# A change to a kernel

A Trainium2 kernel in raw Bass. Each change is traced through the code before it is run; then its result is given, and at the end why.

## The inputs

From the reference program:

~~~python
D_MODEL = 1024
BATCH = 1
SEQ = 1024
DEPTH = 1
MEM_LEN = 256
SB_HEADS = 8
SB_HEAD_DIM = D_MODEL // 16
SB_WIDTH = SB_HEADS * SB_HEAD_DIM
SB_BLOCK = 128
RET_HEADS = 4
RET_QK_DIM = D_MODEL // 8
RET_V_DIM = 2 * RET_QK_DIM
RET_QK_WIDTH = RET_HEADS * RET_QK_DIM
RET_V_WIDTH = RET_HEADS * RET_V_DIM
RET_CHUNK = 128
ROPE_BASE = 10000.0
N_BRANCHES = 2
OFF_SB_Q = 0
OFF_SB_K = OFF_SB_Q + SB_WIDTH
OFF_SB_V = OFF_SB_K + SB_WIDTH
OFF_RET_Q = OFF_SB_V + SB_WIDTH
OFF_RET_K = OFF_RET_Q + RET_QK_WIDTH
OFF_RET_V = OFF_RET_K + RET_QK_WIDTH
OFF_RET_G = OFF_RET_V + RET_V_WIDTH
OFF_GATE = OFF_RET_G + RET_V_WIDTH
IN_WIDTH = OFF_GATE + N_BRANCHES * D_MODEL
MEM_HEADS = 4
MEM_HEAD_DIM = D_MODEL // MEM_HEADS
FFN_HIDDEN = -(-8 * D_MODEL // (3 * 256)) * 256
DN_ALPHA = (2.0 * DEPTH) ** 0.25
DN_BETA = (8.0 * DEPTH) ** -0.25
LN_EPS = 1e-5
kernel_name = "hybrid_stickbreak_retention_deepnorm"
_drawn_inputs = setup_inputs
def setup_inputs(seed: int = 0) -> dict:
    key = jax.random.key(seed)
    ks = jax.random.split(key, 24)
    nrm = lambda k, shape: jax.random.normal(k, shape, jnp.float32)
    def dense(k, fan_in, fan_out, scale=1.0):
        return nrm(k, (DEPTH, fan_in, fan_out)) * (fan_in ** -0.5) * scale
    gain = lambda k: 1.0 + 0.02 * nrm(k, (DEPTH, D_MODEL))
    bias = lambda k, n: 0.02 * nrm(k, (DEPTH, n))
    col_scale = jnp.concatenate([
        jnp.ones((OFF_SB_V,), jnp.float32),
        jnp.full((SB_WIDTH,), DN_BETA, jnp.float32),
        jnp.ones((2 * RET_QK_WIDTH,), jnp.float32),
        jnp.full((RET_V_WIDTH,), DN_BETA, jnp.float32),
        jnp.ones((RET_V_WIDTH + N_BRANCHES * D_MODEL,), jnp.float32)])
    mem_kv_scale = jnp.concatenate([jnp.ones((D_MODEL,), jnp.float32),
                                    jnp.full((D_MODEL,), DN_BETA, jnp.float32)])
    return {
        "x": nrm(ks[0], (BATCH, SEQ, D_MODEL)),
        "mem": nrm(ks[1], (BATCH, MEM_LEN, D_MODEL)),
        "w_in": dense(ks[2], D_MODEL, IN_WIDTH) * col_scale,
        "b_gate": bias(ks[3], N_BRANCHES * D_MODEL),
        "w_sb_o": dense(ks[4], SB_WIDTH, D_MODEL),
        "w_ret_o": dense(ks[5], RET_V_WIDTH, D_MODEL),
        "w_mix_o": dense(ks[6], D_MODEL, D_MODEL, DN_BETA),
        "ln1_g": gain(ks[7]),
        "ln1_b": bias(ks[8], D_MODEL),
        "w_mem_q": dense(ks[9], D_MODEL, D_MODEL),
        "w_mem_kv": dense(ks[10], D_MODEL, 2 * D_MODEL) * mem_kv_scale,
        "w_mem_o": dense(ks[11], D_MODEL, D_MODEL, DN_BETA),
        "ln2_g": gain(ks[12]),
        "ln2_b": bias(ks[13], D_MODEL),
        "w_ffn_in": dense(ks[14], D_MODEL, 2 * FFN_HIDDEN, DN_BETA),
        "w_ffn_out": dense(ks[15], FFN_HIDDEN, D_MODEL, DN_BETA),
        "ln3_g": gain(ks[16]),
        "ln3_b": bias(ks[17], D_MODEL),
    }
def setup_inputs(seed=0):
    import zlib
    import numpy as np
    out = dict(_drawn_inputs(seed))
    spreads = {}
    factors = {'b_gate': 38.346,
     'ln1_g': 7.769,
     'ln1_b': 8.092,
     'ln2_g': 7.929,
     'ln2_b': 7.542,
     'ln3_g': 8.162,
     'ln3_b': 8.212}
    for name, (base, spread) in spreads.items():
        noise = np.random.default_rng([zlib.crc32(name.encode()), seed]).standard_normal(out[name].shape)
        drawn = base * np.exp(spread * noise) if base else spread * noise
        out[name] = __import__('jax').numpy.asarray(drawn.astype(out[name].dtype))
    for name, factor in factors.items():
        out[name] = (out[name] * factor).astype(out[name].dtype)
    return out
~~~

## The kernel

This version passes the check below. Parts that the changes do not touch are left out, as marked.

~~~python
from contextlib import ExitStack
import numpy as np
import concourse.bass as bass
from concourse import mybir
ALU = mybir.AluOpType
ACT = mybir.ActivationFunctionType
F32 = mybir.dt.float32
F32R = mybir.dt.float32r
AX_X = mybir.AxisListType.X
P = 128
D = 1024
SEQ = 1024
HALF = 512
KT = D // P
MEM = 256
# ... lines 16 to 18 left out
RET_HEADS, RET_QK, RET_V = 4, 128, 256
RET_WIDTH = RET_HEADS * RET_V
MEM_HEADS, MEM_DIM = 4, 256
# ... lines 22 to 24 left out
ALPHA = 2.0 ** 0.25
EPS = 1e-5
# ... lines 27 to 30 left out
BLK_GATE_SB, BLK_GATE_RET = 36, 44
CH_RET, CH_GRET, CH_SB, CH_GSB, CH_MIX, CH_MEM, CH_MO, CH_FFN = 0, 24, 40, 56, 64, 72, 96, 104
U_RET, U_GRET, U_SB, U_GSB, U_MIX, U_MEM, U_MO, U_FFN = 0, 40, 56, 136, 148, 156, 180, 188
# ... lines 34 to 39 stand in the diff
        def sem(name):
            return ctx.enter_context(nc.semaphore(name))
        def sb(stack, name, shape, dt=F32):
            return stack.enter_context(nc.sbuf_tensor(name, shape, dt))
        x_hi = sb(ctx, "x_hi", [P, KT, SEQ], F32R)
        x_lo = sb(ctx, "x_lo", [P, KT, SEQ], F32R)
        acc = sb(ctx, "acc", [P, KT, SEQ])
# ... lines 47 to 49 left out
        par = sb(ctx, "par", [P, 64])
# ... lines 51 to 53 left out
        ln_ones = sb(ctx, "ln_ones", [P, P], F32R)
# ... lines 55 to 70 left out
        with ExitStack() as st:
# ... lines 72 to 84 left out
            with ExitStack() as s2:
                sbo_hi, sbo_lo = sb(s2, "sbo_hi", [P, 4, SEQ], F32R), sb(s2, "sbo_lo", [P, 4, SEQ], F32R)
                gate_sb = sb(s2, "gate_sb", [P, 2, SEQ])
# ... lines 88 to 96 stand in the diff
            y_out = sb(st, "y_out", [P, KT, SEQ])
        with ExitStack() as st:
            mem_raw = sb(st, "mem_raw", [P, KT, MEM])
            mem_hi, mem_lo = sb(st, "mem_hi", [P, KT, MEM], F32R), sb(st, "mem_lo", [P, KT, MEM], F32R)
            mk_hi, mk_lo = sb(st, "mk_hi", [P, 2, MEM], F32R), sb(st, "mk_lo", [P, 2, MEM], F32R)
            mv_T = sb(st, "mv_T", [P, 2, MEM])
# ... lines 103 to 110 stand in the diff
                pT_hi = [sb(s2, f"pT_hi{hf}", [P, 2, HALF], F32R) for hf in range(2)]
                pT_lo = [sb(s2, f"pT_lo{hf}", [P, 2, HALF], F32R) for hf in range(2)]
                neg_max, row_sum, inv_sum = ([sb(s2, f"{n}{hf}", [P, 4]) for hf in range(2)]
                                             for n in ("neg_max", "row_sum", "inv_sum"))
        unit = ctx.enter_context(nc.psum_tensor("unit", [P, 2, SEQ], F32))
        aux = ctx.enter_context(nc.psum_tensor("aux", [P, 4, HALF], F32))
        w_loaded = [sem(f"w_loaded{s}") for s in range(2)]
        w_hi_done, w_split, chunk_started = sem("w_hi_done"), sem("w_split"), sem("chunk_started")
# ... lines 119 to 122 left out
        unit_ready = sem("unit_ready")
        unit_drained = [sem(f"unit_drained{s}") for s in range(2)]
# ... lines 125 to 137 left out
        sqkv_hi, stick_scanned, w_ready, wt_ready, wt_hi, wt_split, sbo_ready, sbo_stored = (
            sem(n) for n in ("sqkv_hi", "stick_scanned", "w_ready", "wt_ready", "wt_hi", "wt_split",
                             "sbo_ready", "sbo_stored"))
        sbo_hi_done, sbo_split, branch_summed = sem("sbo_hi_done"), sem("sbo_split"), sem("branch_summed")
        mem_loaded, mem_hi_done, mem_split = sem("mem_loaded"), sem("mem_hi_done"), sem("mem_split")
        mkq_hi, s_ready, max_ready, neg_ready, exp_done, inv_ready, prob_ready = (
# ... lines 144 to 157 stand in the diff
        def _(sp):
            sp.dma_start(ident[:], consts[0]).then_inc(consts_loaded, 16)
            sp.dma_start(causal[:], consts[1]).then_inc(consts_loaded, 16)
            sp.dma_start(par[:], params).then_inc(consts_loaded, 16)
# ... lines 162 to 168 left out
            for s in range(2):
                sp.dma_start(w_raw[:, s, :], stream8[s]).then_inc(w_loaded[s], 16)
            stream(stream8, 2, 2, 140, 8 * P)
# ... lines 172 to 181 stand in the diff
                with pool.Fori(0, count // 2) as i:
                    for s in range(2):
                        c = i * 2 + (chunk + s)
                        pool.wait_ge(w_loaded[s], i * 16 + (chunk // 2 + 1) * 16)
                        pool.wait_ge(chunk_started, c)
                        pool.tensor_tensor(w_hi[s][:, 0:width], w_raw[:, s, 0:width], one[:].to_broadcast([P, width]),
                                           ALU.mult).then_inc(w_hi_done, 1)
                        pool.wait_ge(w_hi_done, c + 1)
                        pool.tensor_tensor(w_lo[s][:, 0:width], w_raw[:, s, 0:width], f32(w_hi[s][:, 0:width]),
                                           ALU.subtract).then_inc(w_split, 1)
            pool.memset(one[:], 1.0).then_inc(one_ready, 1)
            pool.wait_ge(one_ready, 1)
            for s in range(2):
# ... lines 195 to 198 left out
                pool.tensor_tensor(w_lo[s][:], w_raw[:, s, :], f32(w_hi[s][:]), ALU.subtract).then_inc(w_split, 1)
            def single(c):
                s = c % 2
                pool.wait_ge(w_loaded[s], (c // 2 + 1) * 16)
                pool.wait_ge(chunk_started, c)
                pool.tensor_tensor(w_hi[s][:], w_raw[:, s, :], one[:].to_broadcast([P, D]), ALU.mult
# ... lines 205 to 227 stand in the diff
                pe.matmul(out, l_hi, r_lo, start=start, stop=False, skip_group_check=True)
                pe.matmul(out, l_hi, r_hi, start=False, stop=False, skip_group_check=True)
                return pe.matmul(out, l_lo, r_hi, start=False, stop=stop, skip_group_check=True)
# ... lines 231 to 242 stand in the diff
                    for j, (out, cols) in enumerate(outs):
# ... lines 244 to 250 stand in the diff
                        last = pe.matmul(out, w_lo[s][:, wk], hi[:, k, cols], start=False, stop=(k == kts - 1),
                                         skip_group_check=True)
                return last
            def halves(u):
                return [(u[:, h * HALF:(h + 1) * HALF], slice(h * HALF, (h + 1) * HALF)) for h in range(2)]
# ... lines 256 to 395 left out
            with pe.Fori(0, 2) as i:
                for c in range(2):
                    u = free_unit(U_GSB, GU, i, c)
                    project(i * 4 + (CH_GSB + c), c, halves(u), x_hi, x_lo).then_inc(unit_ready, 1)
                for c in range(2):
                    for j in range(2):
# ... lines 402 to 442 stand in the diff
                        t = pe.transpose(aux[:, mt, dt * P:(dt + 1) * P], mv_T[:, dt, mt * P:(mt + 1) * P], ident[:])
                t.then_inc(turn_ready, 1)
            def mem_head(h, more):
# ... lines 446 to 486 left out
                if more:
                    mem_chunk(h + 1, 3, u, 1).then_inc(unit_ready, 1)
                values(1, 3 if more else 1)
                if more:
                    mem_queries(h + 1, 4, free_unit(base, XU, h, 4))
# ... lines 492 to 516 stand in the diff
                chunk, first = chunk + 8, first + 8
        @block.scalar
        def _(act):
# ... lines 520 to 556 left out
                def deviation(hf):
                    act.wait_ge(norm_ready, h * 2 + (hf + 1))
                    act.wait_ge(r_rstd_ready, h * 2 + hf)
                    act.activation(r_mean2[:], aux[:, 2, :], ACT.Square).then_inc(r_mean_sq, 1)
                    act.wait_ge(r_var, h * 2 + (hf + 1))
                    act.activation(r_mean2[:], r_rstd[:], ACT.Sqrt).then_inc(r_std, 1)
# ... lines 563 to 590 left out
            with act.Fori(0, SB_PAIRS // 2) as i:
                for pp in range(2):
# ... lines 593 to 618 left out
                    for s in range(19):
# ... lines 620 to 631 left out
                        for hf, k in gate_pieces(s - 1):
                            if k == KT - 1:
                                act.wait_ge(gate_half_ready, count(2, hf + 1))
                                act.activation(early_gate[:, bass.ds(i * 2 + pp, 1), hf * HALF:(hf + 1) * HALF
                                                          ].rearrange("p a t -> p (a t)"), aux[:, 3, :], ACT.Sigmoid,
                                               bias=par[:, bass.ds(i * 4 + (50 + pp), 1)]).then_inc(gate_half_made, 1)
# ... lines 638 to 640 left out
            with act.Fori(0, 2) as i:
                for j in range(2):
                    act.wait_ge(unit_ready, i * GU + (U_GSB + j + 1))
                    act.wait_ge(branch_summed, i * 4)
                    act.activation(gate_sb[:, j, :], unit[:, j, :], ACT.Sigmoid,
                                   bias=par[:, bass.ds(i * 4 + (48 + j), 1)]).then_inc(unit_drained[j], 1)
            def split_a(m, before, value):
# ... lines 648 to 695 stand in the diff
                act.wait_ge(unit_ready, h * XU + k)
                act.activation(mk_hi[:], mem_unit(0), ACT.Copy, scale=MEM_DIM ** -0.5).then_inc(mkq_hi, 1)
            def mem_values(h, k, s):
                act.wait_ge(unit_ready, h * XU + k)
                act.activation(mv_T[:], mem_unit(s), ACT.Copy).then_inc(unit_drained[s], 1)
# ... lines 701 to 707 stand in the diff
            def mem_head(h, more):
                base = U_MEM + 5
                def exponent(hf):
# ... lines 711 to 731 left out
                store(0, 1 if more else 0)
                if more:
                    mem_values(h, base + 2, 0)
# ... lines 735 to 748 stand in the diff
                with act.Fori(0, kts) as j:
                    act.wait_ge(unit_ready, j * 2 + (first + 1))
                    act.activation(silu_h[:], unit[:, 0, :], ACT.Silu).then_inc(unit_drained[0], 1)
                    act.wait_ge(unit_drained[1], j + (first // 2 + 1))
                    act.activation(a_hi[:, bass.ds(j, 1), :].rearrange("p a t -> p (a t)"), hidden[:], ACT.Copy
# ... lines 754 to 760 stand in the diff
            dve.memset(f32(ret_ones[:]), 1.0 / RET_V).then_inc(consts_ready, 1)
            dve.memset(f32(ln_ones[:]), 1.0 / D)
            dve.wait_ge(consts_loaded, 48)
# ... lines 764 to 894 left out
            with dve.Fori(0, 2) as i:
                for g in range(2):
                    for j in range(2):
# ... lines 898 to 907 left out
                        dve.tensor_tensor(r, r, gate, ALU.add).then_inc(branch_summed, 1)
            def split_a(m):
                for k in range(KT):
                    dve.wait_ge(m.a_hi, k + 1)
# ... lines 912 to 966 stand in the diff
                                  ALU.subtract).then_inc(mem_split, 4)
            def keys(h):
                dve.wait_ge(mkq_hi, h * 3 + 1)
                dve.scalar_tensor_tensor(out=mk_lo[:], in0=unit[:, 0, :].rearrange("p (a t) -> p a t", a=2)[:, :, 0:MEM],
                                         scalar=MEM_DIM ** -0.5, in1=f32(mk_hi[:]), op0=ALU.mult, op1=ALU.subtract
                                         ).then_inc(unit_drained[0], 1)
            def queries_and_v(h):
                dve.wait_ge(mkq_hi, h * 3 + 2)
                dve.tensor_tensor(mq_lo[:, 0, :], unit[:, 0, :], f32(mq_hi[:, 0, :]), ALU.subtract
                                  ).then_inc(unit_drained[0], 1)
                dve.wait_ge(turn_hi, h * 3 + 1)
                dve.tensor_tensor(mv_lo[:], aux[:, 0:2, 0:MEM_DIM], f32(mv_hi[:]), ALU.subtract).then_inc(turn_split, 1)
                dve.wait_ge(mkq_hi, h * 3 + 3)
                dve.tensor_tensor(mq_lo[:, 1, :], unit[:, 1, :], f32(mq_hi[:, 1, :]), ALU.subtract
                                  ).then_inc(unit_drained[1], 1)
            def mem_head(h, more):
# ... lines 983 to 1007 left out
                probabilities(1)
                split_p(0)
# ... lines 1010 to 1023 stand in the diff
                with dve.Fori(0, kts) as j:
                    dve.wait_ge(unit_ready, j * 2 + (first + 2))
                    dve.wait_ge(unit_drained[0], j + (first // 2 + 1))
                    dve.wait_ge(hid_lo, j + tiles)
                    dve.tensor_tensor(hidden[:], unit[:, 1, :], silu_h[:], ALU.mult).then_inc(unit_drained[1], 1)
                    dve.wait_ge(hid_hi, j + (tiles + 1))
                    dve.tensor_tensor(a_lo[:, bass.ds(j, 1), :].rearrange("p a t -> p (a t)"), hidden[:],
                                      f32(a_hi[:, bass.ds(j, 1), :].rearrange("p a t -> p (a t)")), ALU.subtract
                                      ).then_inc(hid_lo, 1)
# ... lines 1033 to 1039 stand in the diff
    q0 = max(hf * HALF, kb * P)
    return hf, kb, q0, (hf + 1) * HALF - q0
def stick_step(s):
# ... lines 1043 to 1050 left out
def weight_streams(w_in, w_sb_o, w_ret_o, w_mix_o, w_mem_q, w_mem_kv, w_mem_o, w_ffn_in, w_ffn_out):
    win, kv, q = blocks_of(w_in), blocks_of(w_mem_kv), blocks_of(w_mem_q)
    ret_o, sb_o, ffn_in, ffn_out = blocks_of(w_ret_o), blocks_of(w_sb_o), blocks_of(w_ffn_in), blocks_of(w_ffn_out)
    eight, seven = [], []
# ... lines 1055 to 1061 left out
        eight += [win[BLK_SB_Q + p], win[BLK_SB_V + p], win[BLK_SB_K + p], win[gate]]
    for n in range(0, KT, 4):
        eight += [win[BLK_GATE_SB + n], win[BLK_GATE_SB + n + 1],
# ... lines 1065 to 1071 stand in the diff
        for j in range(j0, j0 + kts):
            eight += [ffn_in[j], ffn_in[FFN_TILES + j]]
        (eight if kts == 8 else seven).extend(ffn_out[n][:, j0:j0 + kts] for n in range(KT))
# ... lines 1075 to 1077 left out
def rope_tables():
    half = RET_QK // 2
# ... lines 1080 to 1096 left out
    eight, seven = weight_streams(*(np.asarray(w)[0] for w in (
        w_in, w_sb_o, w_ret_o, w_mix_o, w_mem_q, w_mem_kv, w_mem_o, w_ffn_in, w_ffn_out)))
# ... lines 1099 to 1111 left out
    args.append(nc.dram_tensor("outT", (D, SEQ), F32, kind="ExternalOutput").ap())
# ... lines 1113 to 1115 left out
~~~

## The check

Each version is built for the chip and then run in the instruction-level simulator with its race detector on. The run must end, and the outputs must be finite and agree with the reference within bounds. A version can fail by a data race, a semaphore race, a deadlock, NaN or inf, wrong values, a read of memory that it has not written, or a refusal by the build. The simulator fills memory that was never written with NaN and refuses most reads of bytes that still belong to an earlier tile.

## Change 1, to the kernel above

~~~diff
--- before.py
+++ after.py
@@ -34,6 +34,8 @@
 RU, SU, GU, XU = 10, 20, 6, 6
 def f32(ap):
     return ap.bitcast(F32)
+def half(hf):
+    return slice(hf * HALF, (hf + 1) * HALF)
 def layer_program(nc, xT, memT, stream8, stream7, params, rope, consts, outT):
     ctx = ExitStack()
     with ctx:
@@ -88,9 +90,10 @@
         with ExitStack() as st:
             a_hi, a_lo = sb(st, "a_hi", [P, KT, SEQ], F32R), sb(st, "a_lo", [P, KT, SEQ], F32R)
             with ExitStack() as s2:
-                st_hi, st_lo = sb(s2, "st_hi", [P, HALF], F32R), sb(s2, "st_lo", [P, HALF], F32R)
-                sqr = sb(s2, "sqr", [P, HALF])
-                sqr_hi, sqr_lo = sb(s2, "sqr_hi", [P, HALF], F32R), sb(s2, "sqr_lo", [P, HALF], F32R)
+                st_hi, st_lo, sqr_hi, sqr_lo = ([sb(s2, f"{n}{hf}", [P, HALF], F32R) for hf in range(2)]
+                                                for n in ("st_hi", "st_lo", "sqr_hi", "sqr_lo"))
+                sqr = [sb(s2, f"sqr{hf}", [P, HALF]) for hf in range(2)]
+            with ExitStack() as s2:
                 silu_h = sb(s2, "silu_h", [P, SEQ])
                 hidden = sb(s2, "hidden", [P, SEQ])
         with ExitStack() as st:
@@ -103,8 +106,8 @@
             mv_hi, mv_lo = sb(st, "mv_hi", [P, 2, MEM_DIM], F32R), sb(st, "mv_lo", [P, 2, MEM_DIM], F32R)
             with ExitStack() as s2:
                 ln_mean2, ln_rstd = sb(s2, "ln_mean2", [P, SEQ]), sb(s2, "ln_rstd", [P, SEQ])
-                ln_t = sb(s2, "ln_t", [P, 2, SEQ])
-                ln_x = sb(s2, "ln_x", [P, 2, SEQ])
+                ln_t = sb(s2, "ln_t", [P, 4, HALF])
+                ln_x = sb(s2, "ln_x", [P, 4, HALF])
             with ExitStack() as s2:
                 mq_hi, mq_lo = sb(s2, "mq_hi", [P, 2, SEQ], F32R), sb(s2, "mq_lo", [P, 2, SEQ], F32R)
                 prob = [sb(s2, f"prob{hf}", [P, 4, MEM]) for hf in range(2)]
@@ -144,14 +147,16 @@
             sem(n) for n in ("mkq_hi", "s_ready", "max_ready", "neg_ready", "exp_done", "inv_ready", "prob_ready"))
         turn_ready, turn_hi, turn_split = sem("turn_ready"), sem("turn_hi"), sem("turn_split")
         silu_read, hid_hi, hid_lo = sem("silu_read"), sem("hid_hi"), sem("hid_lo")
-        y_ready, out_stored = sem("y_ready"), sem("out_stored")
+        scaled_odd, y_ready, out_stored = sem("scaled_odd"), sem("y_ready"), sem("out_stored")
         class Norm:
             def __init__(self, tag):
-                (self.a_hi, self.a_split, self.summed, self.stat_hi, self.stat_sq, self.sqr_hi, self.stat_split, self.sums_taken,
-                 self.mean_sq, self.var, self.std, self.rstd, self.centered, self.scaled, self.affine, self.hi,
-                 self.done) = (sem(f"{tag}_{n}") for n in (
-                     "a_hi", "a_split", "summed", "stat_hi", "stat_sq", "sqr_hi", "stat_split", "sums_taken", "mean_sq", "var",
-                     "std", "rstd", "centered", "scaled", "affine", "hi", "done"))
+                (self.a_hi, self.a_split, self.summed, self.first_half, self.added, self.last_summed, self.stat_hi,
+                 self.stat_sq, self.sqr_hi, self.stat_split, self.sums_taken, self.mean_sq, self.var, self.std,
+                 self.rstd, self.centered, self.scaled, self.affine, self.hi, self.done) = (
+                    sem(f"{tag}_{n}") for n in (
+                        "a_hi", "a_split", "summed", "first_half", "added", "last_summed", "stat_hi", "stat_sq",
+                        "sqr_hi", "stat_split", "sums_taken", "mean_sq", "var", "std", "rstd", "centered", "scaled",
+                        "affine", "hi", "done"))
         n1, n2, n3 = Norm("n1"), Norm("n2"), Norm("n3")
         block = ctx.enter_context(nc.Block())
         @block.sync
@@ -172,10 +177,11 @@
             stream(stream7, 0, 142, 8, 7 * P)
             stream(stream8, 142, 150, 14, 8 * P)
             stream(stream7, 8, 164, 8, 7 * P)
-            for k in range(KT):
-                sp.wait_ge(y_ready, k + 1)
-                sp.dma_start(outT[k * P:(k + 1) * P, :], y_out[:, k, :]).then_inc(out_stored, 16)
-            sp.wait_ge(out_stored, 16 * KT)
+            for q in range(2 * KT):
+                hf, k = divmod(q, KT)
+                sp.wait_ge(y_ready, q + 1)
+                sp.dma_start(outT[k * P:(k + 1) * P, half(hf)], y_out[:, k, half(hf)]).then_inc(out_stored, 16)
+            sp.wait_ge(out_stored, 16 * 2 * KT)
         @block.gpsimd
         def _(pool):
             def split(chunk, count, width):
@@ -205,23 +211,30 @@
                                    ).then_inc(w_hi_done, 1)
                 pool.wait_ge(w_hi_done, c + 1)
                 pool.tensor_tensor(w_lo[s][:], w_raw[:, s, :], f32(w_hi[s][:]), ALU.subtract).then_inc(w_split, 1)
-            def normed_lo(m):
-                for k in range(KT):
-                    pool.wait_ge(m.hi, k + 1)
-                    pool.tensor_tensor(x_lo[:, k, :], ln_x[:, k % 2, :], f32(x_hi[:, k, :]), ALU.subtract
+            def normed_lo(m, qs):
+                for q in qs:
+                    hf, k = divmod(q, KT)
+                    pool.wait_ge(m.hi, q + 1)
+                    pool.tensor_tensor(x_lo[:, k, half(hf)], ln_x[:, q % 4, :], f32(x_hi[:, k, half(hf)]), ALU.subtract
                                        ).then_inc(m.done, 1)
-            split(2, CH_MEM + 2, 8 * P)
-            single(CH_MEM + 4)
-            normed_lo(n1)
-            single(CH_MEM + 5)
-            split(CH_MEM + 6, CH_FFN - CH_MEM - 6, 8 * P)
-            single(CH_FFN)
-            normed_lo(n2)
-            single(CH_FFN + 1)
+            split(2, CH_MEM, 8 * P)
+            normed_lo(n1, range(3))
+            single(CH_MEM + 2)
+            normed_lo(n1, range(3, KT))
+            single(CH_MEM + 3)
+            normed_lo(n1, range(KT, 2 * KT))
+            split(CH_MEM + 4, CH_FFN + 2 - CH_MEM - 4, 8 * P)
+            normed_lo(n2, range(2 * KT))
             split(CH_FFN + 2, 142 - CH_FFN - 2, 8 * P)
             split(142, 8, 7 * P)
             split(150, 14, 8 * P)
             split(164, 8, 7 * P)
+            for q in range(1, 2 * KT, 2):
+                hf = q // KT
+                pool.wait_ge(n3.centered, q + 1)
+                pool.wait_ge(n3.rstd, hf + 1)
+                pool.tensor_tensor(ln_t[:, q % 4, :], ln_t[:, q % 4, :], ln_rstd[:, half(hf)], ALU.mult
+                                   ).then_inc(scaled_odd, 1)
         @block.tensor
         def _(pe):
             def triple(out, l_hi, l_lo, r_hi, r_lo, start, stop):
@@ -231,12 +244,12 @@
             def free_unit(first, per, i, k):
                 pe.wait_ge(unit_drained[k % 2], i * (per // 2) + (first // 2 + k // 2))
                 return unit[:, k % 2, :]
-            def project(chunk, s, outs, hi, lo, kts=KT, w0=0, arrived=None, mid=None):
+            def project(chunk, s, outs, hi, lo, kts=KT, w0=0, arrived=None, before=0, mid=None, begins=True):
                 pe.wait_ge(w_split, chunk + 1)
                 last = None
                 for k in range(kts):
                     if arrived:
-                        pe.wait_ge(arrived, k + 1)
+                        pe.wait_ge(arrived, before + k + 1)
                     if mid and k == kts // 2:
                         mid()
                     wk = slice((w0 + k) * P, (w0 + k + 1) * P)
@@ -244,7 +257,7 @@
                         first = k == 0
                         x = pe.matmul(out, w_hi[s][:, wk], lo[:, k, cols], start=first, stop=False,
                                       skip_group_check=True)
-                        if k == 0 and j == 0 and w0 == 0:
+                        if k == 0 and j == 0 and w0 == 0 and begins:
                             x.then_inc(chunk_started, 1)
                         pe.matmul(out, w_hi[s][:, wk], hi[:, k, cols], start=False, stop=False,
                                   skip_group_check=True)
@@ -402,41 +415,62 @@
                         u = free_unit(U_GSB, GU, i, 2 + 2 * c + j)
                         project(i * 4 + (CH_GSB + 2 + c), c, halves(u), sbo_hi, sbo_lo, kts=4, w0=4 * j,
                                 arrived=sbo_split).then_inc(unit_ready, 1)
-            def residual(m, chunk, first, kts, arrived, stats):
-                def sums(count, half, n0, n7):
+            def residual(m, chunk, first, kts, arrived, stats, next_chunk=False):
+                def sums(count, hf, n0, n7, counts_chunk=False):
                     pe.wait_ge(m.stat_split, count)
                     for b, (hi, lo) in enumerate(((st_hi, st_lo), (sqr_hi, sqr_lo))):
-                        pe.matmul(aux[:, 2 * b + half, :], ln_ones[:], lo[:], start=n0, stop=False,
-                                  skip_group_check=True)
-                        x = pe.matmul(aux[:, 2 * b + half, :], ln_ones[:], hi[:], start=False, stop=n7,
+                        x = pe.matmul(aux[:, 2 * b + hf, :], ln_ones[:], lo[hf][:], start=n0, stop=False,
+                                      skip_group_check=True)
+                        if counts_chunk and b == 0:
+                            x.then_inc(chunk_started, 1)
+                        x = pe.matmul(aux[:, 2 * b + hf, :], ln_ones[:], hi[hf][:], start=False, stop=n7,
                                       skip_group_check=True)
                     x.then_inc(m.sums_taken, 1)
-                def body(i, is_first):
-                    for j in range(2):
-                        mid = None
-                        if stats and (j or not is_first):
-                            def mid(j=j):
-                                sums(i * 4 + (1 if j else -1), 0, bool(is_first and j), False)
-                        u = free_unit(first, 2, i, j)
-                        last = project(i * 2 + (chunk + j), j, halves(u), a_hi, a_lo, kts=kts, arrived=arrived, mid=mid)
-                        last.then_inc(unit_ready, 1)
-                        if mid:
-                            sums(i * 4 + (2 if j else 0), 1, bool(is_first and j), False)
+                def block(i, j, is_first=False):
+                    mid = None
+                    if stats and (j or not is_first):
+                        def mid():
+                            sums(i * 4 + (1 if j else -1), 0, is_first, False)
+                    u = free_unit(first, 2, i, j)
+                    last = project(i * 2 + (chunk + j), j, halves(u), a_hi, a_lo, kts=kts, arrived=arrived, mid=mid)
+                    last.then_inc(unit_ready, 1)
+                    if mid:
+                        sums(i * 4 + (2 if j else 0), 1, is_first, False)
                 if not stats:
                     with pe.Fori(0, 4) as i:
-                        body(i, False)
+                        for j in range(2):
+                            block(i, j)
                     return
-                body(0, True)
-                with pe.Fori(1, 4) as i:
-                    body(i, False)
-                sums(15, 0, False, True)
+                for j in range(2):
+                    block(0, j, True)
+                with pe.Fori(1, 3) as i:
+                    for j in range(2):
+                        block(i, j)
+                block(3, 0)
+                halves_u = halves(free_unit(first, 2, 3, 1))
+                project(chunk + 7, 1, halves_u[0:1], a_hi, a_lo, kts=kts, mid=lambda: sums(13, 0, False, False)
+                        ).then_inc(m.first_half, 1)
+                project(chunk + 7, 1, halves_u[1:2], a_hi, a_lo, kts=kts, mid=lambda: sums(14, 1, False, False),
+                        begins=False).then_inc(unit_ready, 1)
+                sums(15, 0, False, True, counts_chunk=next_chunk)
                 sums(16, 1, False, True)
-            residual(n1, CH_MIX, U_MIX, KT, n1.a_split, True)
-            def mem_chunk(h, c, u, j):
+            residual(n1, CH_MIX, U_MIX, KT, n1.a_split, True, next_chunk=True)
+            def mem_chunk(h, c, u, j, begins=True):
                 return project(h * 6 + (CH_MEM + c), c % 2, [(u[:, j * HALF:j * HALF + MEM], slice(0, MEM))],
-                               mem_hi, mem_lo)
-            def mem_queries(h, c, u, arrived=None):
-                project(h * 6 + (CH_MEM + c), c % 2, halves(u), x_hi, x_lo, arrived=arrived).then_inc(unit_ready, 1)
+                               mem_hi, mem_lo, begins=begins)
+            def mem_queries(h, c, u):
+                project(h * 6 + (CH_MEM + c), c % 2, halves(u), x_hi, x_lo).then_inc(unit_ready, 1)
+            def as_normed(m, chunk, first, begins=True):
+                for hf in range(2):
+                    for c in range(2):
+                        k = (first + c) % 2
+                        if hf == 0:
+                            pe.wait_ge(unit_drained[k], (first + c) // 2)
+                        x = project(chunk + c, c, [(unit[:, k, half(hf)], half(hf))], x_hi, x_lo,
+                                    arrived=m.done if c == 0 else None, before=hf * KT,
+                                    begins=hf == 0 and (c == 1 or begins))
+                        if hf:
+                            x.then_inc(unit_ready, 1)
             def turn_mem_v():
                 for dt in range(2):
                     for mt in range(2):
@@ -492,25 +526,27 @@
                     turn_mem_v()
                     mem_queries(h + 1, 5, free_unit(base, XU, h, 5))
             pe.wait_ge(mem_split, KT)
-            for k in range(2):
-                u = free_unit(U_MEM, XU, 0, k)
-                mem_chunk(0, 2 * k, u, 0)
-                mem_chunk(0, 2 * k + 1, u, 1).then_inc(unit_ready, 1)
-            mem_queries(0, 4, free_unit(U_MEM, XU, 0, 2), n1.done)
-            pe.wait_ge(unit_drained[1], U_MEM // 2 + 1)
+            u = free_unit(U_MEM, XU, 0, 0)
+            mem_chunk(0, 0, u, 0, begins=False)
+            mem_chunk(0, 1, u, 1).then_inc(unit_ready, 1)
+            as_normed(n1, CH_MEM + 2, U_MEM + 1)
+            u = free_unit(U_MEM, XU, 0, 3)
+            mem_chunk(0, 4, u, 0)
+            mem_chunk(0, 5, u, 1).then_inc(unit_ready, 1)
+            pe.wait_ge(unit_drained[1], U_MEM // 2 + 2)
             turn_mem_v()
-            mem_queries(0, 5, free_unit(U_MEM, XU, 0, 3))
             with pe.Fori(0, MEM_HEADS - 1) as h:
                 mem_head(h, True)
             mem_head(MEM_HEADS - 1, False)
-            residual(n2, CH_MO, U_MO, KT, n2.a_split, True)
+            residual(n2, CH_MO, U_MO, KT, n2.a_split, True, next_chunk=True)
             chunk, first, tiles = CH_FFN, U_FFN, 0
             for part, kts in enumerate(FFN_PARTS):
-                with pe.Fori(0, kts) as j:
+                if part == 0:
+                    as_normed(n2, chunk, first, begins=False)
+                with pe.Fori(0 if part else 1, kts) as j:
                     for g in range(2):
                         u = free_unit(first, 2, j, g)
-                        project(j * 2 + (chunk + g), g, halves(u), x_hi, x_lo,
-                                arrived=n2.done if part == 0 and g == 0 else None).then_inc(unit_ready, 1)
+                        project(j * 2 + (chunk + g), g, halves(u), x_hi, x_lo).then_inc(unit_ready, 1)
                 chunk, first, tiles = chunk + 2 * kts, first + 2 * kts, tiles + kts
                 pe.wait_ge(hid_lo, tiles)
                 residual(n3, chunk, first, kts, None, part == 2)
@@ -648,48 +684,75 @@
                 for k in range(KT):
                     act.wait_ge(before, value(k))
                     act.activation(a_hi[:, k, :], acc[:, k, :], ACT.Copy).then_inc(m.a_hi, 1)
-            def statistics(m, first, by_drain):
-                with act.Fori(0, KT // 2) as i:
+            def statistics(m, first, by_drain, between=None):
+                def half_block(i, j, hf):
+                    r = acc[:, bass.ds(i * 2 + j, 1), half(hf)].rearrange("p a t -> p (a t)") if not isinstance(i, int) else \
+                        acc[:, 6 + j, half(hf)]
+                    act.wait_ge(m.sums_taken, i * 4 + 2 * j)
+                    act.activation(st_hi[hf][:], r, ACT.Copy).then_inc(m.stat_hi, 1)
+                    act.activation(sqr[hf][:], r, ACT.Square).then_inc(m.stat_sq, 1)
+                def block(i, j):
+                    if by_drain:
+                        act.wait_ge(unit_drained[j], i + (first // 2 + 1))
+                    else:
+                        act.wait_ge(m.summed, i * 2 + (j + 1))
+                    for hf in range(2):
+                        half_block(i, j, hf)
+                def mean_square(hf):
+                    act.wait_ge(m.sums_taken, 2 * KT - 1 + hf)
+                    act.activation(ln_mean2[:, half(hf)], aux[:, hf, :], ACT.Square).then_inc(m.mean_sq, 1)
+                def root(hf):
+                    act.wait_ge(m.var, hf + 1)
+                    act.activation(ln_mean2[:, half(hf)], ln_rstd[:, half(hf)], ACT.Sqrt).then_inc(m.std, 1)
+                with act.Fori(0, KT // 2 - 1) as i:
                     for j in range(2):
-                        if by_drain:
-                            act.wait_ge(unit_drained[j], i + (first // 2 + 1))
+                        block(i, j)
+                block(3, 0)
+                act.wait_ge(m.last_summed, 1)
+                half_block(3, 1, 0)
+                if between:
+                    between[0]()
+                mean_square(0)
+                if by_drain:
+                    act.wait_ge(unit_drained[1], first // 2 + 4)
+                else:
+                    act.wait_ge(m.last_summed, 2)
+                half_block(3, 1, 1)
+                root(0)
+                mean_square(1)
+                if between:
+                    between[1]()
+                root(1)
+            def layer_norm(m, which, between=None):
+                for q in range(2 * KT):
+                    hf, k = divmod(q, KT)
+                    if between and q in between:
+                        between[q]()
+                    g, b = par[:, 16 * which + k:16 * which + k + 1], par[:, 16 * which + 8 + k:16 * which + 9 + k]
+                    if which == 2:
+                        if q % 2:
+                            act.wait_ge(scaled_odd, q // 2 + 1)
                         else:
-                            act.wait_ge(m.summed, i * 2 + (j + 1))
-                        for hf in range(2):
-                            r = acc[:, bass.ds(i * 2 + j, 1), hf * HALF:(hf + 1) * HALF].rearrange("p a t -> p (a t)")
-                            act.wait_ge(m.sums_taken, i * 4 + (2 * j + hf))
-                            act.activation(st_hi[:], r, ACT.Copy).then_inc(m.stat_hi, 1)
-                            act.activation(sqr[:], r, ACT.Square).then_inc(m.stat_sq, 1)
-            def deviation_ln(m):
-                act.wait_ge(m.sums_taken, 2 * KT)
-                act.activation(ln_mean2[:], aux[:, 0:2, :].rearrange("p b t -> p (b t)"), ACT.Square
-                               ).then_inc(m.mean_sq, 1)
-                act.wait_ge(m.var, 1)
-                act.activation(ln_mean2[:], ln_rstd[:], ACT.Sqrt).then_inc(m.std, 1)
-            def layer_norm(m, which, between=None):
-                for k in range(KT):
-                    if between and k in between:
-                        between[k]()
-                    g, b = par[:, 16 * which + k:16 * which + k + 1], par[:, 16 * which + 8 + k:16 * which + 9 + k]
-                    act.wait_ge(m.scaled, k + 1)
-                    if which == 2:
-                        act.activation(y_out[:, k, :], ln_t[:, k % 2, :], ACT.Identity, scale=g, bias=b
+                            act.wait_ge(m.scaled, q // 2 + 1)
+                        act.activation(y_out[:, k, half(hf)], ln_t[:, q % 4, :], ACT.Identity, scale=g, bias=b
                                        ).then_inc(y_ready, 1)
                         continue
-                    if k >= 2:
-                        act.wait_ge(m.done, k - 1)
-                    act.activation(ln_x[:, k % 2, :], ln_t[:, k % 2, :], ACT.Identity, scale=g, bias=b
+                    act.wait_ge(m.scaled, q + 1)
+                    if q >= 4:
+                        act.wait_ge(m.done, q - 3)
+                    act.activation(ln_x[:, q % 4, :], ln_t[:, q % 4, :], ACT.Identity, scale=g, bias=b
                                    ).then_inc(m.affine, 1)
-                    act.wait_ge(m.affine, k + 1)
-                    act.activation(x_hi[:, k, :], ln_x[:, k % 2, :], ACT.Copy).then_inc(m.hi, 1)
+                    act.wait_ge(m.affine, q + 1)
+                    act.activation(x_hi[:, k, half(hf)], ln_x[:, q % 4, :], ACT.Copy).then_inc(m.hi, 1)
             split_a(n1, branch_summed, lambda k: k + 1)
-            statistics(n1, U_MIX, False)
-            act.wait_ge(unit_ready, U_MIX + KT)
-            act.dma_start(mem_raw[:], memT.rearrange("(a p) t -> p a t", p=P)).then_inc(mem_loaded, 16)
-            deviation_ln(n1)
-            act.wait_ge(mem_loaded, 16)
-            for k in range(0, KT, 4):
-                act.activation(mem_hi[:, k:k + 4, :], mem_raw[:, k:k + 4, :], ACT.Copy).then_inc(mem_hi_done, 4)
+            def load_memory():
+                act.wait_ge(unit_ready, U_MIX + KT)
+                act.dma_start(mem_raw[:], memT.rearrange("(a p) t -> p a t", p=P)).then_inc(mem_loaded, 16)
+            def split_memory():
+                act.wait_ge(mem_loaded, 16)
+                for k in range(0, KT, 4):
+                    act.activation(mem_hi[:, k:k + 4, :], mem_raw[:, k:k + 4, :], ACT.Copy).then_inc(mem_hi_done, 4)
+            statistics(n1, U_MIX, False, (load_memory, split_memory))
             def mem_unit(s):
                 return unit[:, s, :].rearrange("p (a t) -> p a t", a=2)[:, :, 0:MEM]
             def keys(h, k):
@@ -701,7 +764,7 @@
             def queries_and_v(h, k):
                 act.wait_ge(unit_ready, h * XU + k)
                 act.activation(mq_hi[:, 0, :], unit[:, 0, :], ACT.Copy).then_inc(mkq_hi, 1)
-                act.wait_ge(turn_ready, h * 3 + (1 if k == U_MEM + 3 else 4))
+                act.wait_ge(turn_ready, h * 3 + 4)
                 act.activation(mv_hi[:], aux[:, 0:2, 0:MEM_DIM], ACT.Copy).then_inc(turn_hi, 1)
                 act.wait_ge(unit_ready, h * XU + (k + 1))
                 act.activation(mq_hi[:, 1, :], unit[:, 1, :], ACT.Copy).then_inc(mkq_hi, 1)
@@ -735,14 +798,18 @@
                 store(1, 3 if more else 1)
                 if more:
                     queries_and_v(h, base + 4)
-            layer_norm(n1, 0, {3: lambda: keys(0, U_MEM + 1), 6: lambda: mem_values(0, U_MEM + 2, 1)})
-            queries_and_v(0, U_MEM + 3)
+            layer_norm(n1, 0, {6: lambda: keys(0, U_MEM + 1)})
+            for k in range(2):
+                act.wait_ge(unit_ready, U_MEM + k + 2)
+                act.activation(mq_hi[:, k, :], unit[:, 1 - k, :], ACT.Copy).then_inc(mkq_hi, 1)
+            mem_values(0, U_MEM + 4, 1)
+            act.wait_ge(turn_ready, 1)
+            act.activation(mv_hi[:], aux[:, 0:2, 0:MEM_DIM], ACT.Copy).then_inc(turn_hi, 1)
             with act.Fori(0, MEM_HEADS - 1) as h:
                 mem_head(h, True)
             mem_head(MEM_HEADS - 1, False)
             split_a(n2, unit_drained[1], lambda k: U_MO // 2)
             statistics(n2, U_MO, False)
-            deviation_ln(n2)
             layer_norm(n2, 1)
             first, tiles = U_FFN, 0
             for part, kts in enumerate(FFN_PARTS):
@@ -754,7 +821,6 @@
                                    ).then_inc(hid_hi, 1)
                 first, tiles = first + 2 * kts + 8, tiles + kts
             statistics(n3, first - 8, True)
-            deviation_ln(n3)
             layer_norm(n3, 2)
         @block.vector
         def _(dve):
@@ -912,55 +978,87 @@
                     dve.tensor_tensor(a_lo[:, k, :], acc[:, k, :], f32(a_hi[:, k, :]), ALU.subtract
                                       ).then_inc(m.a_split, 1)
             def residual(m, first, add_x, stats):
-                with dve.Fori(0, 4) as i:
+                def stat_split(r, hf, c):
+                    dve.wait_ge(m.stat_sq, c)
+                    dve.tensor_tensor(st_lo[hf][:], r, f32(st_hi[hf][:]), ALU.subtract)
+                    dve.tensor_copy(sqr_hi[hf][:], sqr[hf][:]).then_inc(m.sqr_hi, 1)
+                    dve.wait_ge(m.sqr_hi, c)
+                    dve.tensor_tensor(sqr_lo[hf][:], sqr[hf][:], f32(sqr_hi[hf][:]), ALU.subtract
+                                      ).then_inc(m.stat_split, 1)
+                def block(i, j):
+                    r, xh, xl = (t[:, bass.ds(i * 2 + j, 1), :].rearrange("p a t -> p (a t)") if not isinstance(i, int)
+                                 else t[:, 2 * i + j, :] for t in (acc, x_hi, x_lo))
+                    dve.wait_ge(unit_ready, i * 2 + (first + j + 1))
+                    if add_x:
+                        dve.scalar_tensor_tensor(out=r, in0=f32(xh), scalar=ALPHA, in1=unit[:, j, :], op0=ALU.mult,
+                                                 op1=ALU.add).then_inc(unit_drained[j], 1)
+                        dve.wait_ge(unit_drained[j], i + (first // 2 + 1))
+                        dve.scalar_tensor_tensor(out=r, in0=f32(xl), scalar=ALPHA, in1=r, op0=ALU.mult, op1=ALU.add
+                                                 ).then_inc(m.summed, 1)
+                    else:
+                        dve.tensor_tensor(r, r, unit[:, j, :], ALU.add).then_inc(unit_drained[j], 1)
+                    if stats:
+                        for hf in range(2):
+                            stat_split(r[:, half(hf)], hf, i * 4 + (2 * j + hf + 1))
+                def variance(hf):
+                    dve.wait_ge(m.mean_sq, hf + 1)
+                    dve.scalar_tensor_tensor(out=ln_rstd[:, half(hf)], in0=aux[:, 2 + hf, :], scalar=EPS,
+                                             in1=ln_mean2[:, half(hf)], op0=ALU.add, op1=ALU.subtract
+                                             ).then_inc(m.var, 1)
+                if not stats:
+                    with dve.Fori(0, 4) as i:
+                        for j in range(2):
+                            block(i, j)
+                    return
+                with dve.Fori(0, 3) as i:
                     for j in range(2):
-                        n = i * 2 + j
-                        r = acc[:, bass.ds(n, 1), :].rearrange("p a t -> p (a t)")
-                        dve.wait_ge(unit_ready, i * 2 + (first + j + 1))
-                        if add_x:
-                            xh = f32(x_hi[:, bass.ds(n, 1), :].rearrange("p a t -> p (a t)"))
-                            xl = f32(x_lo[:, bass.ds(n, 1), :].rearrange("p a t -> p (a t)"))
-                            dve.scalar_tensor_tensor(out=r, in0=xh, scalar=ALPHA, in1=unit[:, j, :], op0=ALU.mult,
-                                                     op1=ALU.add).then_inc(unit_drained[j], 1)
-                            dve.wait_ge(unit_drained[j], i + (first // 2 + 1))
-                            dve.scalar_tensor_tensor(out=r, in0=xl, scalar=ALPHA, in1=r, op0=ALU.mult, op1=ALU.add
-                                                     ).then_inc(m.summed, 1)
+                        block(i, j)
+                block(3, 0)
+                for hf in range(2):
+                    r, u = acc[:, 7, half(hf)], unit[:, 1, half(hf)]
+                    if hf:
+                        dve.wait_ge(unit_ready, first + KT)
+                    else:
+                        dve.wait_ge(m.first_half, 1)
+                    if add_x:
+                        x = dve.scalar_tensor_tensor(out=r, in0=f32(x_hi[:, 7, half(hf)]), scalar=ALPHA, in1=u,
+                                                     op0=ALU.mult, op1=ALU.add)
+                        if hf:
+                            x.then_inc(unit_drained[1], 1)
+                            dve.wait_ge(unit_drained[1], first // 2 + 4)
                         else:
-                            dve.tensor_tensor(r, r, unit[:, j, :], ALU.add).then_inc(unit_drained[j], 1)
-                        if not stats:
-                            continue
-                        for hf in range(2):
-                            c = i * 4 + (2 * j + hf + 1)
-                            dve.wait_ge(m.stat_sq, c)
-                            dve.tensor_tensor(st_lo[:], r[:, hf * HALF:(hf + 1) * HALF], f32(st_hi[:]), ALU.subtract)
-                            dve.tensor_copy(sqr_hi[:], sqr[:]).then_inc(m.sqr_hi, 1)
-                            dve.wait_ge(m.sqr_hi, c)
-                            dve.tensor_tensor(sqr_lo[:], sqr[:], f32(sqr_hi[:]), ALU.subtract).then_inc(m.stat_split, 1)
-            def center(m, k):
-                dve.tensor_tensor(ln_t[:, k % 2, :], acc[:, k, :], aux[:, 0:2, :].rearrange("p b t -> p (b t)"),
-                                  ALU.subtract).then_inc(m.centered, 1)
-            def deviation(m):
-                dve.wait_ge(m.mean_sq, 1)
-                dve.scalar_tensor_tensor(out=ln_rstd[:], in0=aux[:, 2:4, :].rearrange("p b t -> p (b t)"), scalar=EPS,
-                                         in1=ln_mean2[:], op0=ALU.add, op1=ALU.subtract).then_inc(m.var, 1)
-                center(m, 0)
-                center(m, 1)
-                dve.wait_ge(m.std, 1)
-                dve.reciprocal(ln_rstd[:], ln_mean2[:]).then_inc(m.rstd, 1)
-                dve.wait_ge(m.rstd, 1)
+                            x.then_inc(m.added, 1)
+                            dve.wait_ge(m.added, 1)
+                        dve.scalar_tensor_tensor(out=r, in0=f32(x_lo[:, 7, half(hf)]), scalar=ALPHA, in1=r,
+                                                 op0=ALU.mult, op1=ALU.add).then_inc(m.last_summed, 1)
+                    else:
+                        dve.tensor_tensor(r, r, u, ALU.add).then_inc(unit_drained[1] if hf else m.last_summed, 1)
+                    if hf:
+                        variance(0)
+                    stat_split(r, hf, 15 + hf)
+                deviation(m, 0)
+                variance(1)
+            def deviation(m, hf):
+                dve.wait_ge(m.std, hf + 1)
+                dve.reciprocal(ln_rstd[:, half(hf)], ln_mean2[:, half(hf)]).then_inc(m.rstd, 1)
             def layer_norm(m, last, between=None):
-                for k in range(KT):
-                    if between and k in between:
-                        between[k]()
-                    t = ln_t[:, k % 2, :]
-                    if k >= 2:
-                        dve.wait_ge(y_ready if last else m.affine, k - 1)
-                        center(m, k)
-                    dve.wait_ge(m.centered, k + 1)
-                    dve.tensor_tensor(t, t, ln_rstd[:], ALU.mult).then_inc(m.scaled, 1)
+                for q in range(2 * KT):
+                    hf, k = divmod(q, KT)
+                    if between and q in between:
+                        between[q]()
+                    if q == KT:
+                        deviation(m, 1)
+                    t = ln_t[:, q % 4, :]
+                    if q >= 4:
+                        dve.wait_ge(y_ready if last else m.affine, q - 3)
+                    dve.tensor_tensor(t, acc[:, k, half(hf)], aux[:, hf, :], ALU.subtract).then_inc(m.centered, 1)
+                    if last and q % 2:
+                        continue
+                    dve.wait_ge(m.centered, q + 1)
+                    dve.wait_ge(m.rstd, hf + 1)
+                    dve.tensor_tensor(t, t, ln_rstd[:, half(hf)], ALU.mult).then_inc(m.scaled, 1)
             split_a(n1)
             residual(n1, U_MIX, True, True)
-            deviation(n1)
             for k in range(0, KT, 4):
                 dve.wait_ge(mem_hi_done, k + 4)
                 dve.tensor_tensor(mem_lo[:, k:k + 4, :], mem_raw[:, k:k + 4, :], f32(mem_hi[:, k:k + 4, :]),
@@ -1010,14 +1108,18 @@
                 split_p(1)
                 if more:
                     queries_and_v(h + 1)
-            layer_norm(n1, False, {4: lambda: keys(0)})
-            queries_and_v(0)
+            layer_norm(n1, False, {7: lambda: keys(0)})
+            for k in range(2):
+                dve.wait_ge(mkq_hi, k + 2)
+                dve.tensor_tensor(mq_lo[:, k, :], unit[:, 1 - k, :], f32(mq_hi[:, k, :]), ALU.subtract
+                                  ).then_inc(unit_drained[1 - k], 1)
+            dve.wait_ge(turn_hi, 1)
+            dve.tensor_tensor(mv_lo[:], aux[:, 0:2, 0:MEM_DIM], f32(mv_hi[:]), ALU.subtract).then_inc(turn_split, 1)
             with dve.Fori(0, MEM_HEADS - 1) as h:
                 mem_head(h, True)
             mem_head(MEM_HEADS - 1, False)
             split_a(n2)
             residual(n2, U_MO, True, True)
-            deviation(n2)
             layer_norm(n2, False)
             first, tiles = U_FFN, 0
             for part, kts in enumerate(FFN_PARTS):
@@ -1033,7 +1135,6 @@
                 first, tiles = first + 2 * kts, tiles + kts
                 residual(n3, first, part == 0, part == 2)
                 first += 8
-            deviation(n3)
             layer_norm(n3, True)
 def ret_tile(t):
     hf, kb = (0, t) if t < 4 else (1, t - 4)
@@ -1065,7 +1166,9 @@
                   np.concatenate([sb_o[n], sb_o[n + 1]], 1), np.concatenate([sb_o[n + 2], sb_o[n + 3]], 1)]
     eight += list(blocks_of(w_mix_o))
     for h in range(MEM_HEADS):
-        eight += [kv[2 * h], kv[2 * h + 1], kv[KT + 2 * h], kv[KT + 2 * h + 1], q[2 * h], q[2 * h + 1]]
+        k_h, v_h, q_h = kv[2 * h:2 * h + 2], kv[KT + 2 * h:KT + 2 * h + 2], q[2 * h:2 * h + 2]
+        for w in (k_h, v_h, q_h) if h else (k_h, q_h, v_h):
+            eight += list(w)
     eight += list(blocks_of(w_mem_o))
     j0 = 0
     for kts in FFN_PARTS:
~~~

### Trace

1. Hunks in diff order.
 - A `half(hf)` slice helper is added.
 - Statistics buffers become pairs. `silu_h` and `hidden` move to their own stack, overlapping the pairs.
 - `ln_t` and `ln_x` become four half-width slots of the same size.
 - New semaphores: `scaled_odd`, and per norm `first_half`, `added`, `last_summed`.
 - The output is stored in 16 half tiles.
 - Pool: `normed_lo` works by half tile, its splits are reordered, and n3's odd scalings move there.
 - PE: `project` gains `before` and `begins`. `residual` halves its last block. `as_normed` is new, and the order of head 0 changes.
 - ACT and DVE: statistics, deviation and layer norm go by half.
 - Host: head 0's weights are ordered k, q, v.

2. Space. x_hi, x_lo and acc take 98304 bytes. The weight slots (w_raw, w_hi, w_lo, by their use) take 24576. a_hi and a_lo take 65536, and ten statistics buffers take 20480. That is 208896. `par` adds 256, and the [P, P] constants (ident, causal, `ln_ones`) about 1536, giving about 210700 against about 208 KiB. The printed part fits. Lines 47-70 are left out, so the exact total cannot be formed.

3. Overlaid buffers. Within the a_hi/a_lo stack, the mem stack holds 34 KiB. `ln_mean2`/`ln_rstd` then lie at 34-42 KiB, `ln_t` at 42-50 and `ln_x` at 50-58, all over `a_lo`. Does ACT write `ln_mean2` while PE reads `a_lo`? `mean_square(0)` waits `sums_taken` 15, raised by a matmul after the last projection. The Trainium skill's TensorE page says MATMULs start and complete in program order, so this closes. `y_out` covers `a_hi` and is written later still.

4. Statistics pairs. For block n, half hf, ACT waits `sums_taken >= 2n`. The previous reader of `st_hi[hf]` is sum 2n-1+hf, which is at most 2n. For n=0 the wait is 0; for n=3 it is 6, covering sums 5 and 6; for n=7 it is 14, covering 13 and 14. PE takes sum 14 in the middle of the second half of chunk 7, from `stat_split` 14, made by block n=6. No cycle.

5. Last block. `first_half` lets DVE read `unit[:, 1, half(0)]` while PE writes `half(1)`. A row of 1024 fp32 is two banks, so the banks differ. DVE does half 0, split 15, half 1's sum, then `variance(0)`. That needs `mean_sq` 1, hence sum 15, hence split 15, already issued. Then split 16 needs `stat_sq` 16. ACT reaches it after `last_summed` 2 or the drain, both raised before `variance(0)`. ACT's `root(0)` follows, then `mean_square(1)`. No deadlock. `variance(0)` reads bank aux 2 while PE's sum 16 writes banks 1 and 3.

6. Does the early `chunk_started` count in `sums(15, ..., counts_chunk=True)` free a slot too soon? For n1 it raises the count from 72 to 73, in place of chunk 72 (`begins=False`). Pool may then write chunk 73 into slot 1. Its previous user is chunk 71, whose matmuls precede the sums in PE order. This closes. The second half of chunk 71 also passes `begins=False`, so nothing is counted twice.

7. Pool progress. `split(2, CH_MEM, ...)` covers chunks 2..73, and 73 gets its count from step 6. `single(74)` needs 74, which chunk 73's start gives once `mem_split` is 8; DVE makes that before its layer norm. `single(75)` needs 75, given by the first matmul of `as_normed`, which needs `done` 1; `normed_lo(n1, range(3))` supplies 3. ACT's `keys(0)` at q=6 needs unit U_MEM+1, ready after chunk 73. No cycle.

8. `as_normed` and slot reuse. The slot rule is `pool.wait_ge(chunk_started, c)` before writing `w_hi[c % 2]`. A count of c means chunk c-1 has started (step 6's early counts apart). That proved chunk c-2 finished only while PE finished each chunk's matmuls before it started the next chunk. Now PE runs, for n1:
 - hf=0, c=0: chunk 74, slot 0; count becomes 75.
 - hf=0, c=1: chunk 75, slot 1; count becomes 76, since `begins=hf == 0 and (c == 1 or begins)`.
 - hf=1, c=0: chunk 74 again, reading `w_hi[0]` and `w_lo[0]`, each k behind `m.done >= 8 + k + 1`.
 - hf=1, c=1: chunk 75 again, slot 1.
 Chunk 76 belongs in slot 0 and waits for 76, a count reached before the third item. Does something else hold Pool back?

9. Pool issues `single(CH_MEM + 3)`, `normed_lo(n1, range(KT, 2 * KT))`, then `split(CH_MEM + 4, ...)`. In trip i=0, s=0, c=76, the waits are `w_loaded[0]` (a DMA into `w_raw`) and `chunk_started` 76. Then Pool writes `w_hi[0][:, 0:width]`, raises `w_hi_done`, and writes `w_lo[0]`. Program order puts this after the `normed_lo` op that raises `n1.done` to 16. PE's k=7 reads of hf=1, c=0 wait for that same 16: `pe.wait_ge(arrived, before + k + 1)` with before=8. The value that admits PE's read is raised by the op directly before Pool's write. PE then reads `w_hi[0][:, 896:1024]` in three matmuls per output, and no increment from them is waited on by Pool. The `unit_ready` of this projection is not a Pool wait. The pair is unordered on every schedule.

10. Could the column order save it? Pool starts at column 0, and PE may already be at k=7. That is timing only. Columns 896:1024 are written by the same Pool instruction with no semaphore from the reader, and the earlier k reads are unordered too. Chunk 77 in slot 1 waits for 77, chunk 76's start, which follows hf=1, c=1 on PE; slot 1 is safe.

11. The same for n2: sums counts chunk 104, and hf=0, c=1 counts 105, making 106. After `normed_lo(n2, range(2 * KT))` Pool splits chunk 106 into slot 0 on `chunk_started >= 106`, while PE's hf=1, c=0 reads chunk 104 there. This is a second instance.

12. Remaining places. `turn_mem_v` overwrites aux banks 0 and 1 after the drain of V, behind `n1.done` 16, so the centering reads are finished. `mq_hi[:, k]` takes unit slot 1-k, matching first=157. The host order k, q, v matches chunks 72..77. n3's odd q: Pool waits `centered` q+1 and `rstd`, ACT waits `scaled_odd`, and DVE reuses the slot after `y_ready` q-3. Even q gives `scaled` q//2+1. The `silu_h` overlay is written only after n2's statistics have been consumed.

13. Weighing. No stall appears on the printed lines, and the arithmetic is otherwise kept. The fault met first is Pool's write of chunk 76 over `w_hi[0]`, unordered with PE's second-half reads of chunk 74; FFN repeats it. Values might survive by timing, but the race detector should report the unordered pair. The forecast is a data race in SBUF.

Verdict before the run: it fails with a data race (chance of passing: 5 in 100).

### Result

The version failed with a data race.

~~~text
RaceCondition: Single-core race (core 0)
WRITE(w_hi0) without proper synchronization with prior op READ(w_hi0) which is PE instruction #5714, but this WRITE is only synchronized with PE instructions through #5689.
Prior Instruction I-3401 :  PE Matmult out=[dt.float32@unit_set+1536:[[2048, 128], [1, 512]]] in=[dt.float32r@x_hi_set+512:[[8192, 128], [1, 512]], dt.float32r@w_hi0_set:[[1024, 128], [1, 128]]] start_tensor_calc=False stop_tensor_calc=False tile_size=(128, 128) tile_position=(0, 0) 
Current Instruction I-300 :  PL TensorTensor wait:S[chunk_started]>=R[Pool_tmp_297] out=[dt.float32r@w_hi0_set:[[1024, 128], [1, 1024]]] in=[dt.float32@w_raw_set:[[2048, 128], [1, 1024]], dt.float32@one_set:[[1, 128], [0, 1024]]] op=AluOpType.mult  update:S[w_hi_done]++1
~~~

## Trying a fix

Steps 8 and 9 found it: the write of `w_hi0` is Pool's for chunk 76; the prior read, PE #5714 (`unit_set+1536`, `x_hi_set+512`), is chunk 74's second half, k=0. Chunk 75's count must follow that half; one change in `as_normed` also mends step 11.

~~~diff
--- before.py
+++ after.py
@@ -469,5 +469,5 @@
                         x = project(chunk + c, c, [(unit[:, k, half(hf)], half(hf))], x_hi, x_lo,
                                     arrived=m.done if c == 0 else None, before=hf * KT,
-                                    begins=hf == 0 and (c == 1 or begins))
+                                    begins=hf == c and (c == 1 or begins))
                         if hf:
                             x.then_inc(unit_ready, 1)
~~~

Chunk 74 still counts to 75 at its first half; 76 now comes with the first matmul of chunk 75's second half, behind every read of slot 0. Pool needs only 75 for chunk 75 and raises `n1.done` to 16 before it waits for 76, so no cycle arises. For n2 the counts are 105 and 106 likewise. Totals are unchanged. The remaining risk is a second fault in the halved statistics or in left-out lines of `mem_head`. Chance of passing: 88 in 100.

The patched version passed the check.

The run confirms that one moved count cures the fault: chunk 75's count now follows chunk 74's last read, while chunk 75's first half still runs before it. It was not run on a chip. The halved layer norm stays; what goes is the overlap of Pool's write of chunk 76, and of 106, with the even chunk's second half. That the reported write was chunk 76's was inferred from the code, since its trip number is not printed. The n2 call shares the line.

## Why change 1 failed

The rule comes from the code. `pool.wait_ge(chunk_started, c)` admits Pool to slot `c % 2` once chunk c-1 is counted, which in change 1 is at its start (step 6's early counts apart). That proves chunk c-2 finished only while PE finishes chunk c-2 before it starts chunk c-1, as it did before the change. The Trainium skill's TensorE page says MATMULs complete in program order, so a count raised by a matmul after the last reader's matmuls releases the slot safely.

A chip would be exposed too: nothing in the code keeps Pool from replacing weights that PE still reads. Not run there.

The trace in hindsight. Steps 8 and 9 decided it. Step 9 worked out k=7, while the message names k=0; step 10 already held the earlier k reads unordered. Step 11's second instance follows from the code but is not in the message; the patched version lacks it. One detail of step 9 is false: for each output, two matmuls read `w_hi[0][:, 896:1024]`, and the third reads `w_lo[0]`. The conclusion does not depend on it. The last sentence of step 5 pictures an overlap that cannot occur: PE's sum 16 waits for `stat_split` 16, which DVE raises after `variance(0)`. The banks differ as it says, and nothing rests on the overlap. Step 2's total was partial. The pass of the patched version, which differs in one line, settles for the simulator the doubts on space, overlays, last-block order and n3's shared scaling.

To carry over. When a change interleaves two chunks that were contiguous, recheck what each "started" count proves about the earlier slot user. If that count alone holds the writer back, the increment that completes it must follow the last read of the slot it releases.
